# A change to a kernel

A Trainium2 kernel in raw Bass. Each change is traced through the code before it is run; then its result is given, and at the end why.

## The inputs

From the reference program:

~~~python
D_MODEL = 1024
BATCH = 1
SEQ = 128
DEPTH = 2
DEC_BATCH = 1
DEC_SEQ = 256
PAST_LEN = 128
GRID_W = 64
HEAD_DIM = 64
NA_HEADS = 4
NA_WIN_H = 8
NA_WIN_W = 16
MLA_HEADS = 6
MLA_Q_RANK = 256
MLA_KV_RANK = 128
MLA_NOPE_DIM = 64
MLA_ROPE_DIM = 32
MLA_V_DIM = 64
MLA_QK_DIM = MLA_NOPE_DIM + MLA_ROPE_DIM
SWA_HEADS = 6
SWA_KV_HEADS = 2
SWA_WINDOW = 128
ROPE_BASE = 10000.0
Q_BLOCK = 128
N_EXPERTS = 16
N_EXPERT_GROUPS = 4
EXPERTS_PER_GROUP = N_EXPERTS // N_EXPERT_GROUPS
TOP_K = 2
D_EXPERT = 512
RMS_EPS = 1e-6
N_MOD = 6
NA_IN = 3 * NA_HEADS * HEAD_DIM
MLA_IN = MLA_Q_RANK + MLA_KV_RANK + MLA_ROPE_DIM
SWA_IN = (SWA_HEADS + 2 * SWA_KV_HEADS) * HEAD_DIM
IN_WIDTH = NA_IN + MLA_IN + SWA_IN
MIX_WIDTH = NA_HEADS * HEAD_DIM + MLA_HEADS * MLA_V_DIM + SWA_HEADS * HEAD_DIM
kernel_name = "hybrid_prefix_flow_trunk_step"
~~~

The reference program's inputs, by name, type and shape:

~~~text
x_prompt: float32 [1, 128, 1024]
x_sample: float32 [1, 256, 1024]
c: float32 [1, 1024]
cache_na_k: float32 [1, 2, 128, 4, 64]
cache_na_v: float32 [1, 2, 128, 4, 64]
cache_mla_ckv: float32 [1, 2, 128, 128]
cache_mla_kpe: float32 [1, 2, 128, 32]
cache_swa_k: float32 [1, 2, 128, 2, 64]
cache_swa_v: float32 [1, 2, 128, 2, 64]
c_ctx: float32 [1024]
w_ada: float32 [2, 1024, 6144]
b_ada: float32 [2, 6144]
g_attn: float32 [2, 1024]
w_in: float32 [2, 1024, 1824]
g_mla_q: float32 [2, 256]
w_mla_qb: float32 [2, 256, 576]
g_mla_kv: float32 [2, 128]
w_mla_kvb: float32 [2, 128, 768]
na_rpb: float32 [2, 4, 15, 31]
swa_sink: float32 [2, 6]
w_out: float32 [2, 1024, 1024]
g_ffn: float32 [2, 1024]
w_router: float32 [1024, 16]
b_router: float32 [16]
w_gate: float32 [2, 16, 1024, 512]
w_up: float32 [2, 16, 1024, 512]
w_down: float32 [2, 16, 512, 1024]
g_final: float32 [1024]
~~~

## The kernel

This version passes the check below. Parts that the changes do not touch are left out, as marked.

~~~python
from contextlib import ExitStack
import numpy as np
import concourse.bass as bass
from concourse import mybir
F32 = mybir.dt.float32
F32R = mybir.dt.float32r
BF16 = mybir.dt.bfloat16
I32 = mybir.dt.int32
ALU = mybir.AluOpType
ACT = mybir.ActivationFunctionType
AX = mybir.AxisListType
P = 128
D = 1024
KT = D // P
DEPTH = 2
TP = 128
TS = 256
T = TP + TS
NT = T // P
TK = T + 128
GW = 64
GR = TS // GW
HD = 64
NAH, NWH, NWW = 4, 8, 16
MH, QR, KR, ND, RD, VD = 6, 256, 128, 64, 32, 64
QKD = ND + RD
SH, SKV = 6, 2
SWIN = 128
NE, NG, EPG, TOPK = 16, 4, 4, 2
DE = 512
EPS = 1e-6
# ... lines 32 to 37 left out
BIG = 2048.0
TW = 2 * GW
DRS = 2 * GR - 1
# ... lines 41 to 43 left out
PASSES = NT
MOE_CH = 3 * NE
# ... lines 46 to 49 left out
ADA_ALL = ADA_FIRST + ADA_ATT + ADA_ROUTE[0] + ADA_BETWEEN + ADA_ROUTE[1]
# ... lines 51 to 53 left out
STREAM = [[("in", i) for i in IN_ORDER] + [("out", i) for i in range(N_OUT)] for _ in range(DEPTH)]
# ... lines 55 to 57 left out
MOE_AT = [len(x) for x in STREAM]
LAYER_AT = [0, MOE_AT[0] + MOE_CH]
assert all((a + b) % SLOTS == 0 for a, b in zip(MOE_AT, LAYER_AT)) and LAYER_AT[1] % SLOTS == 0
PARTS = {("in", 2): 2, ("in", 3): 6, ("out", 0): 3, ("out", 1): 3}
# ... lines 62 to 69 stand in the diff
KEPT_W = CONST_W - 2 * TS
def constants():
    c = np.zeros((P, CONST_W), np.float32)
    def put(name, v, rows=slice(0, P)):
        a, w = CONST[name]
        c[rows, a:a + w] = v
    i = np.arange(P)
# ... lines 77 to 86 stand in the diff
    put("rotm", r, slice(0, QKD))
    put("iota", i[None, :] + 1)
    t = np.arange(TS)
    row, col = (t // GW).astype(np.float32), (t % GW).astype(np.float32)
    def angles(rot):
        per = rot // 2
        inv = (np.float32(10000.0) ** (-np.arange(0, per, 2, dtype=np.float32) / np.float32(per))).astype(np.float32)
        return np.concatenate([row[:, None] * inv, col[:, None] * inv], axis=-1).astype(np.float32)
    a = angles(HD)
    cs, sn = np.cos(a).T, np.sin(a).T
    put("cos", np.concatenate([cs, cs, cs, cs]))
    put("sin", np.concatenate([-sn, sn, -sn, sn]))
    a = angles(RD)
    cs, sn = np.cos(a).T, np.sin(a).T
    put("cosm", np.concatenate([cs, cs]), slice(ND, QKD))
    put("sinm", np.concatenate([-sn, sn]), slice(ND, QKD))
    q = np.arange(GW)
    start = np.clip(q - NWW // 2, 0, GW - NWW)
    ok = (q[None, :] >= start[:, None]) & (q[None, :] < start[:, None] + NWW)
    put("colmask", np.where(np.concatenate([ok, ok]), 0.0, NEG))
    qp = np.arange(P)
    kp = np.arange(TS)
    put("swamask", np.concatenate([np.where(np.abs(kp[None, :] - (qt * P + qp[:, None])) <= SWIN, 0.0, NEG)
# ... lines 110 to 116 stand in the diff
    return [rows[0]] + [j for pair in zip(rows[1:] + [None], turned) for j in pair if j]
def ada_in_step(i):
    if i % 2 or i // 2 > len(ADA_ATT):
        return []
# ... lines 121 to 125 left out
def job_order():
# ... lines 127 to 149 left out
    at, signalled, busy, where = 0, [0] * NB, [None] * NB, {}
    for j in order:
# ... lines 152 to 156 left out
        before = {busy[k] for k in taken if busy[k] is not None}
# ... lines 158 to 179 left out
    return (PIECES + KT) * l + PIECES * which
def roots_before(l, which):
    return 4 * l + 3 * which
def build(nc, A, C_dram, O):
# ... lines 184 to 193 stand in the diff
        cst = sb("cst", [P, KEPT_W])
        zT = sb("zT", [P, KT, T])
        hT = sb("hT", [P, KT, T])
        vT = sb("vT", [P, 2, P])
        modT = sb("modT", [P, DEPTH, 48, 2])
        gain = sb("gain", [P, 2, KT, 2])
# ... lines 200 to 206 stand in the diff
        st = sb("st", [P, 4, 6, 2])
        nsink = sb("nsink", [P, DEPTH, 3, 2])
        wr = sb("wr", [P, KT, NE])
# ... lines 210 to 223 stand in the diff
                at[0] = base
# ... lines 225 to 231 stand in the diff
        vecs = c3(carve(2 * P), 2)
        swaf = carve(2 * TS)
        qna = c3(carve(2 * T, 0), 2)
        kna = c3(carve(2 * TK), 2)
        vna = c3(carve(4 * NAH * HD), 4)
        kpeT = carve(TK)
        mq = c3(carve(MH * T), MH)
        mk_at = at[0]
        mk = c3(carve(MH * TK), MH)
        mv = c3(carve(4 * MH * VD), 4)
        swq = c3(carve(3 * T), 3)
        swk = carve(TK)
        swv = c3(carve(4 * SKV * HD), 4)
# ... lines 245 to 254 left out
        csk = carve(SKV * HD)
        ckp = carve(QKD)
        sqm = c3(carve(3 * T), 3)
        cq = c3(carve(2 * T, pr_at), 2)
        ropet = c3(carve(2 * TS), 2)
        ckvT = carve(TK)
        bpad = carve(TW)
        swq_sw, swk_sw = hT[:, 3:6, 0:TS], arow[:, 0:TS]
        rows_o = hT[:, 6:8, :].rearrange("p a b -> p (a b)")[:, 0:4 * P + RD]
        grow = c3(carve(2 * D, 0), 2)
        xs_hi, xs_lo = (c3(carve(D, src=work_r), KT) for _ in range(2))
        ysb = c3(carve(2 * D), 2)
        sa = carve(DE)
# ... lines 268 to 277 stand in the diff
        assert at[0] <= 6 * D
        hrow = [grow[:, 0, :], grow[:, 1, :], carve(D, 6 * D)]
        rlog = carve(T)
        yl = carve(2 * NT * D, yl_at).rearrange("p (t k d) -> p t k d", t=NT, k=2)
        def cv(name):
            a, w = CONST[name]
            return cst[:, a:a + w]
        ident, ones = cv("ident"), cv("ones")
        hscr = nc.dram_tensor("hscr", [T, D], F32, kind="Internal").ap()
        yscr = nc.dram_tensor("yscr", [TOPK * T, D], F32, kind="Internal").ap()
        bscr = nc.dram_tensor("bscr", [DEPTH * NAH * DRS, GW * TW], F32, kind="Internal").ap()
        bmscr = nc.dram_tensor("bmscr", [P, DEPTH, 2 * NAH * TS], F32, kind="Internal").ap()
        every_bank = ctx.enter_context(nc.psum_tensor("bank", [P, 8, 512], F32))
        banks = [every_bank[:, b, :] for b in range(8)]
# ... lines 292 to 294 left out
        bS = (bA, bG, bU, bY[0])
# ... lines 296 to 299 left out
        s_chainv = sem("s_chainv")
# ... lines 301 to 335 left out
        s_rexp = sem("s_rexp")
        s_mask = sem("s_mask")
        s_counted = sem("s_counted")
        s_cnt = sem("s_cnt")
# ... lines 340 to 345 stand in the diff
        s_xt = sem("s_xt")
        s_xh = sem("s_xh")
        s_xs = sem("s_xs")
        s_hi = sem("s_hi")
        s_lo = sem("s_lo")
        s_hu = sem("s_hu")
        s_gd = sem("s_gd")
        s_gu = sem("s_gu")
        s_sg = sem("s_sg")
        s_a = sem("s_a")
        s_at = sem("s_at")
# ... lines 357 to 364 left out
        s_gf = {(l, p): [sem(f"s_g_{l}{p}{i}") for i in range(2)] for l in range(DEPTH) for p in range(1, PASSES)}
        s_scf = {(l, p): [sem(f"s_sc_{l}{p}{i}") for i in range(2)] for l in range(DEPTH) for p in range(1, PASSES)}
# ... lines 367 to 384 left out
        def filled(j, ins):
            ins.then_inc(s_fill[JOB[j][0]], 1)
# ... lines 387 to 391 left out
        def evac(j, ins):
            ins.then_inc(s_evac[JOB[j][0]], 1)
        def read_out(eng, j):
            eng.wait_ge(s_evac[JOB[j][0]], JOB[j][1] + 1)
        class Chain:
            def __init__(self, eng, s):
                self.eng, self.s, self.n = eng, s, 0
            def __call__(self, ins):
                self.n += 1
                ins.then_inc(self.s, 1)
# ... lines 402 to 430 left out
        def chunk_no(l, p, e, kind):
            first = MOE_CH * (PASSES * l + p)
# ... lines 433 to 451 left out
        def _(sp):
# ... lines 453 to 462 left out
            for t in range(NT):
                src = A["x_prompt"][0] if t == 0 else A["x_sample"][0, (t - 1) * P:t * P, :]
                sp.dma_start(xrows[:, t, :], src).then_inc(s_x[t], 16)
            def chunk(l, k, parts):
# ... lines 467 to 473 left out
                for dst, src in parts(ring[slot][:]):
                    sp.dma_start(dst, src).then_inc(s_land[slot], 16)
# ... lines 476 to 506 left out
            for l in range(DEPTH):
# ... lines 508 to 515 left out
                def load(l, p, slot, use, w, e):
                    src = w[l, e] if isinstance(e, int) else w[l, bass.ds(e, 1)].rearrange("a p n -> (a p) n")
                    sp.dma_start(ring[slot][:], src).then_inc(moe_land(l, p, slot, 0)[0], 16)
                def stream(p):
                    n = PASSES * l + p
                    def before(slot):
# ... lines 522 to 529 left out
                    def step(i, u):
                        e = 2 * i + 1 + u
                        for kind, (w, s, back) in enumerate(((wg_d, s_gd, 1), (wu_d, s_gu, 1), (wd_d, s_y, 2))):
# ... lines 533 to 535 left out
                            elif isinstance(i, int) and i == 0:
                                sp.wait_ge((s_gd, s_gu)[slot], n * NE + 1)
# ... lines 538 to 546 left out
                    sp.wait_ge(s_gd, n * NE + NE - 1)
# ... lines 548 to 553 left out
                def skip_streams(p, many):
                    for s in s_land2:
                        wait(sp, s, 16 * (MOE_CH // SLOTS) * ((PASSES - 1) * l + p - 1))
                        for _ in range(many):
                            sp.sem_inc(s, 16 * MOE_CH // SLOTS)
# ... lines 559 to 568 left out
        def _(pe):
            mm = nc.tensor.matmul
# ... lines 571 to 615 left out
            for l in range(DEPTH):
                def ada(j, l=l):
                    kind, x, c = j[0], int(j[1]), int(j[2:])
                    if kind == "A":
                        w = arrived(pe, l, ("ada", x, c)).rearrange("p (k n) -> p k n", k=KT)
                        b = fill_begin((l, j))
                        for k in range(KT):
                            last = mm(b[32 * (k % 4):32 * (k % 4) + 32, :], sil32[:, k, :], w[:, k, :], start=(k < 4), stop=(k >= 4),
                                      skip_group_check=True)
# ... lines 625 to 726 left out
                def scores(i):
# ... lines 728 to 745 left out
                    if t > 0 and g == "swa":
                        for s in range(2):
                            last = mm(b[:, s, 0:TS], identb[:], swab[:, (t - 1) * TS:t * TS], start=False, stop=True,
                                      skip_group_check=True)
# ... lines 750 to 799 left out
                for k in range(KT):
                    h_ready(l, 1, k)
                    last = mm(b[32 * (k % 4):32 * (k % 4) + 32, 0:T], wr32[:, k, :], hT[:, k, :], start=(k < 4), stop=(k >= 4),
                              skip_group_check=True)
# ... lines 804 to 807 left out
                for t in range(NT):
                    last = turn_(b[:, t * P:(t + 1) * P], rlog[:, t * P:(t + 1) * P], ident)
                filled((l, "routerT"), last)
                for i in range(1, 2 * NT):
                    t, h = divmod(i, 2)
                    turn4((l, f"hr{t}{h}"), lambda k: hT[:, 4 * h + k, t * P:(t + 1) * P])
# ... lines 814 to 828 stand in the diff
                for bk in range(NB):
# ... lines 830 to 843 stand in the diff
                        for k in range(KT):
                            last = turn_(bX[k // 4][:, (k % 4) * P:(k % 4 + 1) * P], grow[:, par, k::KT], ident)
                        last.then_inc(s_xt, 1)
                    def product(outs, x_hi, x_lo, slot, m, done):
# ... lines 848 to 850 left out
                        for half, b in enumerate(outs):
                            for k in range(nk):
                                mm(b[:], x_hi[:, k, :], hi[:, k, half, :], start=(k == 0), stop=False)
                                last = mm(b[:], x_lo[:, k, :], hi[:, k, half, :], start=False, stop=False)
                        last.then_inc(s_hu, 1)
                        pe.wait_ge(s_lo, m + 1)
# ... lines 857 to 860 left out
                    def gate_up(e, slots):
                        pe.wait_ge(s_xs, n * NE + e + 1)
                        wait(pe, s_a, n * NE + e)
                        product([bG], xs_hi, xs_lo, slots[0], chunk_no(l, p, e, 0), s_gd)
                        product([bU], xs_hi, xs_lo, slots[1], chunk_no(l, p, e, 1), s_gu)
# ... lines 866 to 869 left out
                    def turn_a(e):
                        pe.wait_ge(s_a, n * NE + e + 1)
                        for k in range(4):
                            last = turn_(bA[:, k * P:(k + 1) * P], sa[:, k::4], ident)
# ... lines 874 to 883 stand in the diff
                        gate_up(e, [place(u, kind)[0] for kind in range(2)])
                        if not last:
                            tokens(e + 1, u, (g0 if u == 0 else g1) + 16 * i + 32)
                        down(e - 1, place(u, 2)[0])
# ... lines 888 to 893 left out
                    step(NE // 2 - 1, 0, last=True)
                    down(NE - 1, SLOTS - 1)
                experts(0)
                pe.wait_ge(s_cnt, l + 1)
# ... lines 898 to 904 stand in the diff
                done = PASSES * (l + 1)
                pe.wait_ge(s_xs, done * NE)
                pe.wait_ge(s_as, done * NE)
# ... lines 908 to 934 left out
        def _(act):
            A_ = nc.scalar.activation
            act.wait_ge(s_silx, 1)
            A_(sil[:, 1, :], sil[:, 0, :], ACT.Exp, scale=-1.0).then_inc(s_silx, 1)
            def copy(j, dst, n, rows=slice(0, P), scale=1.0):
                b = take(act, j)
                src = b[rows, 0:n]
                if len(dst.shape) == 3:
                    src = src.rearrange("p (a b) -> p a b", a=dst.shape[1])
# ... lines 944 to 966 left out
            def ada_row(l, j):
                if j[0] == "A":
                    before = ADA_ALL.index((int(j[1]), int(j[2:]))) - 1
# ... lines 970 to 973 left out
            for l in range(DEPTH):
# ... lines 975 to 1024 left out
                def exps(i):
# ... lines 1026 to 1041 left out
                    for s in range(2):
                        ins = A_(pr[(2 * i + s) % 6][:, 0:n], b[:, s], ACT.Exp, bias=st[:, r, 0, s:s + 1],
# ... lines 1044 to 1072 left out
                A_(rw[:, 0, :], rw[:, 0, :], ACT.Exp, scale=-1.0).then_inc(s_rexp, 1)
# ... lines 1074 to 1080 left out
                def experts(p):
                    n = PASSES * l + p
                    def upper(e, kind, slot, i=0, use=0):
# ... lines 1084 to 1086 left out
                        if not (isinstance(e, int) and e == 0):
                            act.wait_ge(s_hu, m - 1)
                            act.wait_ge(s_lo, m - 1)
                        A_(w_hi[:, slot % 2, :], ring[slot][:], ACT.Copy).then_inc(s_hi, 1)
                    def tokens_upper(e):
                        act.wait_ge(s_xt, n * NE + e + 1)
                        wait(act, s_gu, n * NE + e)
                        A_(xs_hi[:, 0:4, :], bX[0][:].rearrange("p (k s) -> p k s", k=4), ACT.Copy)
                        A_(xs_hi[:, 4:8, :], bX[1][:].rearrange("p (k s) -> p k s", k=4), ACT.Copy).then_inc(s_xh, 1)
                    def silu(e):
                        act.wait_ge(s_gd, n * NE + e + 1)
                        wait(act, s_at, n * NE + e)
                        A_(sa, bG[:], ACT.Silu).then_inc(s_sg, 1)
                    def turned_upper(e):
                        act.wait_ge(s_at, n * NE + e + 1)
                        wait(act, s_y, n * NE + e)
                        A_(aT_hi, bA[:].rearrange("p (k s) -> p k s", k=4), ACT.Copy).then_inc(s_ah, 1)
                    def rows_out(e, par, stored):
# ... lines 1105 to 1107 left out
                        A_(ysb[:, par, 512:1024], bY[1][:], ACT.Copy).then_inc(s_ys, 1)
# ... lines 1109 to 1142 left out
                def skip_experts(p, many):
                    act.wait_ge(s_ys, NE * (PASSES * l + p))
# ... lines 1145 to 1149 left out
                act.wait_ge(s_further, (PASSES - 1) * (l + 1))
                for t in range(NT):
                    act.dma_start(yl[:, t], yscr.rearrange("(k t p) d -> t p k d", k=TOPK, p=P)[t]).then_inc(s_yl[t], 16)
# ... lines 1153 to 1157 left out
        @block.vector
        def _(v):
            tt, ts, stt, tc = (nc.vector.tensor_tensor, nc.vector.tensor_scalar, nc.vector.scalar_tensor_tensor,
                               nc.vector.tensor_copy)
# ... lines 1162 to 1167 stand in the diff
                b = take(v, name)
                evac(name, tc(vT[:, i, 0:n], b[:, 0:n]))
            read_out(v, "vecB")
            tc(sil[:, 0, :], vT[:, 1, 0:16]).then_inc(s_silx, 1)
            v.wait_ge(s_silx, 2)
            chain(ts(sil[:, 2, :], sil[:, 1, :], 1.0, None, ALU.add))
            chain(nc.vector.reciprocal(sil[:, 1, :], sil[:, 2, :]))
            nc.vector.memset(sil32[:, :, 2:32], 0.0)
            tt(sil32[:, :, 0:2].rearrange("p k c -> p c k"), sil[:, 0, :].rearrange("p (c k) -> p c k", c=2),
               sil[:, 1, :].rearrange("p (c k) -> p c k", c=2), ALU.mult).then_inc(s_sil, 1)
            for t in range(NT):
                b = take(v, f"x{t}0")
                evac(f"x{t}0", tc(zT[:, 0:4, t * P:(t + 1) * P], b[:].rearrange("p (a b) -> p a b", a=4)))
            read_out(v, "x20")
            read_out(v, "x21")
            def rsqrt(j, nfeat):
# ... lines 1184 to 1188 left out
                x, y, t1, t2, xh = ns[:, 0, :], ns[:, 1, :], ns[:, 2, :], ns[:, 3, :], ns[:, 5, :]
                ins = ts(x, b[:, 0:NT], 1.0 / nfeat, EPS, ALU.mult, ALU.add)
# ... lines 1191 to 1198 left out
                for i in range(3):
                    chain(tt(t1, y, y, ALU.mult))
                    chain(tt(t2, t1, xh, ALU.mult))
                    ins = stt(y, t2, 1.5, y, ALU.add, ALU.mult)
                    if i < 2:
                        chain(ins)
                ins.then_inc(s_root, 1)
# ... lines 1206 to 1220 left out
            def normalise(j, l, which):
                b = take(v, j)
                def modulate(k):
                    for cond in range(2):
                        x = hT[:, k, sel(cond)]
                        ins = ts(x, x, gain[:, which, k, cond:cond + 1], modT[:, l, 24 * which + k, cond:cond + 1],
                                 ALU.mult, ALU.add)
                    ins.then_inc(s_hv, 1)
                for k in range(KT):
                    ins = tt(hT[:, k, :], zT[:, k, :], b[:, 0:T], ALU.mult)
# ... lines 1231 to 1233 left out
                    elif k % 2 == 0:
                        ins.then_inc(s_xn, 1)
# ... lines 1236 to 1239 left out
            def normalise_last(j):
                b = take(v, j)
                for k in range(KT):
                    ins = stt(hT[:, k, :], zT[:, k, :], vT[:, 1, 16 + k:17 + k], b[:, 0:T], ALU.mult, ALU.mult)
                    if k == KT // 2 - 1:
                        ins.then_inc(s_hv, 1)
                evac(j, ins)
            for l in range(DEPTH):
# ... lines 1248 to 1256 left out
                for i in range(2):
                    b = take(v, (l, f"cq{i}"))
                    ins = tc(cq[:, i, :], b[:, 0:T])
# ... lines 1260 to 1263 left out
                tt(sqm[:, 0:2, :], cq, cq, ALU.mult).then_inc(s_sqm, 1)
# ... lines 1265 to 1267 left out
                tt(sqm[:, 2, :], ckvT[:, 0:T], ckvT[:, 0:T], ALU.mult).then_inc(s_sqm, 1)
# ... lines 1269 to 1273 left out
                for i in range(2):
                    ins = stt(cq[:, i, :], cq[:, i, :], vT[:, 1, 24 + 2 * l + i:25 + 2 * l + i], b[:, 0:T], ALU.mult, ALU.mult)
# ... lines 1276 to 1289 left out
                sw, mla = ("cos", "sin"), ("cosm", "sinm")
# ... lines 1291 to 1299 left out
                rope((l, "rkp"), kpeT[mr, TP:T], lambda b: b[mr, 0:TS], mla, mr, ropet[mr, 1, :]).then_inc(s_kr, 1)
# ... lines 1301 to 1311 left out
                def top(i):
# ... lines 1313 to 1316 left out
                    if pair < 2 and t > 0:
                        v.wait_ge(s_bm, 16 * (l + 1))
                        first = (t - 1) * NAH + 2 * pair
                        chain(tt(b[:, :, 0:TS], b[:, :, 0:TS], bm[:, first:first + 2, :], ALU.add))
                    ins = nc.vector.tensor_reduce(st[:, r, 0, :], b, AX.X, ALU.max, negate=True)
                    if pair >= 5:
                        chain(ins)
                        chain(tt(st[:, r, 0, :], st[:, r, 0, :], nsink[:, l, pair - 5, :], ALU.min))
                        ins = tt(st[:, r, 2, :], st[:, r, 0, :], nsink[:, l, pair - 5, :], ALU.subtract)
                    ins.then_inc(s_max, 1)
                def norm(i):
# ... lines 1328 to 1337 left out
                    for s in range(2):
                        x = pr[(2 * i + s) % 6][:, 0:n]
                        ts(x, x, st[:, r, 4, s:s + 1], None, ALU.mult).then_inc(s_nrm, 1)
# ... lines 1341 to 1355 left out
                def add_squares(n):
# ... lines 1357 to 1359 left out
                    tt(sq_sum, sq_sum, sq_new[n % 2], ALU.add).then_inc(s_sqadd, 1)
                for n in range(KT):
                    b = take(v, (l, f"op{n}"))
                    for cond in range(2):
                        x = zT[:, n, sel(cond)]
                        ins = stt(x, b[:, sel(cond)], modT[:, l, 16 + n, cond:cond + 1], x, ALU.mult, ALU.add)
# ... lines 1366 to 1376 left out
                R = [rw[:, i, :] for i in range(12)]
                def g4(x):
                    return x.rearrange("p (g e) -> p g e", e=EPG)
                def te(x):
                    return x.rearrange("p (t e) -> p t e", t=NT)
                def spread4(x, which):
                    y = g4(x)
                    return (y.unsqueeze(2) if which == "i" else y.unsqueeze(3)).to_broadcast([P, y.shape[1], EPG, EPG])
                before = cv("before").rearrange("p (j i) -> p j i", j=EPG)
# ... lines 1386 to 1395 left out
                evac((l, "routerT"), nc.vector.tensor_reduce(
                    te(R[0]), b[:, 0:T].rearrange("p (t g r) -> p t r g", t=NT, g=4)[:, :, 0:NE, :], AX.X, ALU.add))
                v.wait_ge(s_rexp, l + 1)
                chain(ts(R[1], R[0], 1.0, None, ALU.add))
                chain(nc.vector.reciprocal(R[2], R[1]))
                chain(tt(te(R[3]), te(R[2]), brt[:].unsqueeze(1).to_broadcast([P, NT, NE]), ALU.add))
                beaten(R[3], R[5], NT * NG)
                chain(ts(R[5], R[5], TOPK - 0.5, None, ALU.is_lt))
                chain(tt(R[6], R[3], R[5], ALU.mult))
# ... lines 1405 to 1457 stand in the diff
                        tt(ring_r[slot][:], ring[slot][:], w_hi[:, slot % 2, :].bitcast(F32), ALU.subtract).then_inc(s_lo, 1)
                    def tokens_rest(e):
                        v.wait_ge(s_xh, n * NE + e + 1)
                        for h in range(2):
                            ins = tt(xs_lo[:, 4 * h:4 * h + 4, :], bX[h][:].rearrange("p (k s) -> p k s", k=4),
                                     xs_hi[:, 4 * h:4 * h + 4, :].bitcast(F32), ALU.subtract)
                        ins.then_inc(s_xs, 1)
                    def activate(e, par):
                        tc(gcol[:, par:par + 1], gsl[:, e:e + 1] if isinstance(e, int) else gsl[:, bass.ds(e, 1)]).then_inc(s_gcol, 1)
                        v.wait_ge(s_gcol, n * NE + e + 1)
                        v.wait_ge(s_gu, n * NE + e + 1)
                        v.wait_ge(s_sg, n * NE + e + 1)
                        stt(sa, bU[:], gcol[:, par:par + 1], sa, ALU.mult, ALU.mult).then_inc(s_a, 1)
# ... lines 1471 to 1484 stand in the diff
                    rest(1, 0, place(0, 0)[0])
                    turned_rest(0)
                    rest(1, 1, place(0, 1)[0])
# ... lines 1488 to 1505 left out
                experts(0)
                v.wait_ge(s_cnt, l + 1)
                most = v.value_load(cnti[0:1, 0:1], min_val=0, max_val=T)
# ... lines 1509 to 1515 stand in the diff
                def add_rows(t):
                    v.wait_ge(s_yl[t], 16 * (l + 1))
                    tt(yl[:, t, 0, :], yl[:, t, 0, :], yl[:, t, 1, :], ALU.add).then_inc(s_ysum, 1)
# ... lines 1519 to 1521 left out
                for t in range(NT):
                    cond = 1 if t == 0 else 0
                    for h in range(2):
# ... lines 1525 to 1529 left out
                        for k in range(4):
                            x = zT[:, 4 * h + k, t * P:(t + 1) * P]
                            ins = stt(x, b[:, k * P:(k + 1) * P], modT[:, l, 40 + 4 * h + k, cond:cond + 1], x, ALU.mult, ALU.add)
# ... lines 1533 to 1540 left out
        def _(g):
# ... lines 1542 to 1545 left out
            for l in range(DEPTH):
                g.dma_start(sinks[:, l, :], A["swa_sink"][l:l + 1, :].to_broadcast([P, SH])).then_inc(s_bs, 16)
            g.dma_start(brt[:], A["b_router"].rearrange("(o e) -> o e", o=1).to_broadcast([P, NE])).then_inc(s_bs, 16)
# ... lines 1549 to 1553 left out
            def masked_bias(l):
                for qr in range(GR):
                    for h in range(NAH):
                        src = bass.AP(bscr.tensor, ((l * NAH + h) * DRS + GR - 1 - qr) * GW * TW + GW - 1,
                                      [[TW - 1, GW], [GW * TW, GR], [1, GW]])
                        dst = bm_made[GW * (qr % 2):GW * (qr % 2 + 1), NAH * (qr // 2) + h, :]
                        g.dma_start(dst.rearrange("p (r c) -> p r c", r=GR), src).then_inc(s_bmd, 16)
                g.wait_ge(s_bmd, 16 * GR * NAH * (l + 1))
                b3 = bm_made.rearrange("p h (r c) -> p (h r) c", c=GW)
                nc.gpsimd.tensor_tensor(b3, b3, cv("colmask").unsqueeze(1).to_broadcast([P, 2 * NAH * GR, GW]), ALU.add)\
# ... lines 1564 to 1567 left out
            for l in range(DEPTH):
# ... lines 1569 to 1572 left out
                for dst, src in ((cnk, A["cache_na_k"][0, l].rearrange("t h d -> t (h d)")), (cck, A["cache_mla_ckv"][0, l]),
# ... lines 1574 to 1576 left out
                    g.dma_start(dst, src).then_inc(s_cache, 16)
# ... lines 1578 to 1588 left out
                nc.gpsimd.tensor_copy(mk[ND:QKD, :, :], kpeT[ND:QKD, :].unsqueeze(1).to_broadcast([RD, MH, TK])).then_inc(s_kpr, 1)
                read_out(g, (l, "rows2"))
                for name, src in (("new_na_k", rows_o[:, 0:2 * P]), ("new_mla_ckv", rows_o[:, 2 * P:3 * P]),
# ... lines 1592 to 1596 left out
                    g.dma_start(dst, src).then_inc(s_store, 16)
                g.wait_ge(s_bs, 16 * 4)
                g.wait_ge(s_o, 8 * (l + 1))
                nc.gpsimd.memset(wr32[:, :, NE:32], 0.0).then_inc(s_wr, 1)
                nc.gpsimd.tensor_copy(wr32[:, :, 0:NE], wr[:]).then_inc(s_wr, 1)
# ... lines 1602 to 1604 left out
                def experts(p):
                    n = PASSES * l + p
                    for e in range(-2, NE + 2):
                        if e + 2 < NE:
# ... lines 1609 to 1620 stand in the diff
                most = g.value_load(cnti[0:1, 0:1], min_val=0, max_val=T)
                def experts_and_scatters(p):
                    experts(p)
                    for k in range(2):
# ... lines 1625 to 1631 left out
OUTS = [("y_prompt", (1, TP, D)), ("y_sample", (1, TS, D)), ("new_na_k", (1, DEPTH, TP, NAH, HD)),
# ... lines 1633 to 1651 left out
~~~

## The check

Each version is built for the chip and then run in the instruction-level simulator with its race detector on. The run must end, and the outputs must be finite and agree with the reference within bounds. A version can fail by a data race, a semaphore race, a deadlock, NaN or inf, wrong values, a read of memory that it has not written, or a refusal by the build. The simulator fills memory that was never written with NaN and refuses most reads of bytes that still belong to an earlier tile. The race detector takes semaphore waits and drains, with what follows from them, as order. Queue order serves between TensorE's matmuls and transposes, except in the row-tile case below; on another engine it does not order a compute instruction's write after an earlier compute instruction's read, whatever the distance. It also counts as data races, when nothing orders them, two engines on one PSUM bank and 32-partition quadrant, reads included; two matmuls from different row tiles of one tiling mode into one bank and quadrant; and two Pool instructions in which different Q7 cores both read or both write the same 16 partitions, the cores being counted from each operand's start partition. A wait on an engine's compute instruction covers its earlier compute instructions. Most reads of SBUF or PSUM bytes last written under another tensor's name are refused, padding included.

## Change 1, to the kernel above

~~~diff
--- before.py
+++ after.py
@@ -62,8 +62,8 @@
 NB = 6
 CONST = {}
 _at = 0
-for _n, _w in (("ident", P), ("ones", P), ("tri", P), ("rot", P), ("rotm", QKD), ("iota", P), ("cos", TS), ("sin", TS),
-               ("cosm", TS), ("sinm", TS), ("colmask", GW), ("before", 16), ("tokid", NT), ("swamask", 2 * TS)):
+for _n, _w in (("ident", P), ("ones", P), ("tri", P), ("rotm", QKD), ("iota", P), ("cos", TS), ("sin", TS),
+               ("cosm", TS), ("sinm", TS), ("colmask", GW), ("before", 16), ("tokid", 2 * NT), ("swamask", 2 * TS)):
     CONST[_n] = (_at, _w)
     _at += _w
 CONST_W = _at
@@ -77,10 +77,6 @@
     put("ident", np.eye(P))
     put("ones", 1.0)
     put("tri", (i[:, None] < i[None, :]))
-    sw = (i // HD) * HD + (i % HD + HD // 2) % HD
-    r = np.zeros((P, P))
-    r[sw, i] = 1
-    put("rot", r)
     r = np.zeros((QKD, QKD))
     j = np.arange(RD)
     r[ND + (j + RD // 2) % RD, ND + j] = 1
@@ -110,7 +106,7 @@
                                    for qt in range(2)], axis=1))
     e = np.arange(EPG)
     put("before", np.tile((e[None, :] < e[:, None]).astype(np.float32).reshape(1, 16), (P, 1)))
-    put("tokid", i[:, None] + P * np.arange(NT)[None, :] - BIG)
+    put("tokid", np.stack(np.broadcast_arrays(i[:, None], P * np.arange(NT)[None, :] - BIG), axis=-1).reshape(P, 2 * NT))
     return c
 def ada_jobs(chunks):
     rows, turned = [f"A{x}{c}" for x, c in chunks], [f"B{x}{c}" for x, c in chunks]
@@ -184,10 +180,14 @@
     with ExitStack() as ctx:
         def sb(name, shape, dt=F32):
             return ctx.enter_context(nc.sbuf_tensor(name, shape, dt))
-        def both(name, shape):
+        def both(name, shape, halves=False):
             with ExitStack() as first:
                 plain = first.enter_context(nc.sbuf_tensor(name, shape, F32))
-            return plain, sb(name + "_r", shape, F32R)
+            if not halves:
+                return plain, sb(name + "_r", shape, F32R)
+            with ExitStack() as first:
+                rounded = first.enter_context(nc.sbuf_tensor(name + "_r", shape, F32R))
+            return plain, rounded, sb(name + "_h", shape[:-1] + [2 * shape[-1]], BF16)
         def sem(name):
             return ctx.enter_context(nc.semaphore(name))
         ring, ring_r = zip(*(both(f"ring{i}", [P, CW]) for i in range(SLOTS)))
@@ -200,7 +200,7 @@
         sil = sb("sil", [P, 3, 16])
         sil32 = sb("sil32", [P, KT, 32])
         arow = sb("arow", [P, 512])
-        identb = sb("identb", [P, P], BF16)
+        identb, onesb, trib, iotab = (sb(name, [P, P], BF16) for name in ("identb", "onesb", "trib", "iotab"))
         swab = sb("swab", [P, 2 * TS], BF16)
         sinks = sb("sinks", [P, DEPTH, SH])
         ns = sb("ns", [P, 6, NT])
@@ -210,14 +210,14 @@
         brt = sb("brt", [P, NE])
         cnt = sb("cnt", [P, 4])
         cnti = sb("cnti", [P, 2], I32)
-        idxg = sb("idxg", [P, NE], I32)
-        idxs = sb("idxs", [P, NE], I32)
+        idx = sb("idx", [P, NE, 2], I32)
+        slotf = sb("slotf", [P, NG, EPG, 2])
         gsl = sb("gsl", [P, NE])
         gcol = sb("gcol", [P, 2])
         wqb = sb("wqb", [P, 2, MH * QKD])
         wkvb = sb("wkvb", [P, MH * (ND + VD)])
         WORK = 16384
-        work, work_r = both("work", [P, WORK])
+        work, work_r, work_h = both("work", [P, WORK], halves=True)
         at = [0]
         def carve(n, base=None, src=work):
             if base is not None:
@@ -225,7 +225,7 @@
             a = at[0]
             at[0] += n
             assert at[0] <= WORK, at[0]
-            return src[:, a:a + n]
+            return src[:, 2 * a:2 * at[0]] if src is work_h else src[:, a:a + n]
         def c3(v, a):
             return v.rearrange("p (a b) -> p a b", a=a)
         xrows = c3(carve(NT * D, 0), NT)
@@ -268,10 +268,11 @@
         aT_hi, aT_lo = (c3(carve(DE, src=work_r), 4) for _ in range(2))
         yl_at = at[0]
         w_hi = c3(carve(2 * CW, src=work_r), 2)
-        vals = carve(NT * NE * 4, src=work_r).rearrange("p (t e c) -> p t e c", t=NT, e=NE)
+        vals = carve(NT * NE * 7 // 2, src=work_h).rearrange("p (t e c) -> p t e c", t=NT, e=NE)
+        maskh, rankh = (carve(NT * NE // 2, src=work_h) for _ in range(2))
         rank = carve(NT * NE)
-        wr32 = c3(carve(KT * 32), KT)
-        onehot = carve(2 * NT * EPG * P, 2 * D, work_r).rearrange("p (b t e s) -> p b t e s", b=2, t=NT, e=EPG)
+        wr32 = c3(carve(KT * 32, 2 * D), KT)
+        onehot = carve(NG * NT * EPG * P // 2, 2 * D, work_h).rearrange("p (b t e s) -> p b t e s", b=NG, t=NT, e=EPG)
         rw = c3(carve(12 * 48), 12)
         cmp1 = carve(192).rearrange("p (g j i) -> p g j i", j=4, i=4)
         cmp2 = carve(192).rearrange("p (g j i) -> p g j i", j=4, i=4)
@@ -340,6 +341,10 @@
         s_oneh = sem("s_oneh")
         s_slotp = sem("s_slotp")
         s_slot = sem("s_slot")
+        s_slotf = sem("s_slotf")
+        s_wts = sem("s_wts")
+        s_slotw = sem("s_slotw")
+        s_gsl = sem("s_gsl")
         s_gcol = sem("s_gcol")
         s_rest = sem("s_rest")
         s_g = [sem(f"s_g{i}") for i in range(2)]
@@ -814,15 +819,15 @@
                 for j in route[3:5]:
                     ada(j)
                 pe.wait_ge(s_mask, l + 1)
-                m = rw[:, 4, :].rearrange("p (t e) -> p t e", t=NT)
+                m = maskh.rearrange("p (t e) -> p t e", t=NT)
                 b = fill_begin((l, "rank"))
                 for t in range(NT):
                     for t2 in range(t):
-                        mm(b[:, t * NE:(t + 1) * NE], ones, m[:, t2, :], start=(t2 == 0), stop=False)
-                    last = mm(b[:, t * NE:(t + 1) * NE], cv("tri"), m[:, t, :], start=(t == 0), stop=True)
+                        mm(b[:, t * NE:(t + 1) * NE], onesb[:], m[:, t2, :], start=(t2 == 0), stop=False)
+                    last = mm(b[:, t * NE:(t + 1) * NE], trib[:], m[:, t, :], start=(t == 0), stop=True)
                 filled((l, "rank"), last)
                 for t in range(NT):
-                    last = mm(banks[7][:, 0:NE], ones, m[:, t, :], start=(t == 0), stop=(t == NT - 1))
+                    last = mm(banks[7][:, 0:NE], onesb[:], m[:, t, :], start=(t == 0), stop=(t == NT - 1))
                 last.then_inc(s_counted, 1)
                 for j in route[5:]:
                     ada(j)
@@ -830,14 +835,21 @@
                     pe.wait_ge(s_evac[bk], sum(JOB[j][0] == bk for j in LIST[:LIST.index((l, "y00") if l else (1, BETWEEN[0]))]))
                 def experts(p):
                     n = PASSES * l + p
+                    def by_slot(q, at_, what, n_):
+                        for t in range(NT):
+                            for e in range(EPG):
+                                c = at_ + e * n_
+                                last = mm(bS[q][:, c:c + n_], onehot[:, q, t, e, :], vals[:, t, q * EPG + e, what:what + n_],
+                                          start=(t == 0 and e == 0), stop=(t == NT - 1), skip_group_check=True)
+                        return last
                     for q in range(NG):
                         pe.wait_ge(s_oneh, n * NG + q + 1)
-                        for t in range(NT):
-                            for e in range(EPG):
-                                c = e * 4
-                                last = mm(bS[q][:, c:c + 4], onehot[:, q % 2, t, e, :], vals[:, t, q * EPG + e, :],
-                                          start=(t == 0 and e == 0), stop=(t == NT - 1), skip_group_check=True)
-                        last.then_inc(s_slotp, 1)
+                        by_slot(q, 0, 0, 4).then_inc(s_slotp, 1)
+                    pe.wait_ge(s_wts, l + 1)
+                    for q in range(NG):
+                        pe.wait_ge(s_slot, n * NG + q + 1)
+                        last = by_slot(q, 16, 4, 3)
+                    last.then_inc(s_slotw, 1)
                     def tokens(e, par, land):
                         pe.wait_ge(gathers(l, p)[0][par], land)
                         wait(pe, s_xs, n * NE + e)
@@ -874,10 +886,9 @@
                         last.then_inc(s_at, 1)
                     g0, g1 = gathers(l, p)[1]
                     tokens(0, 0, g0 + 16)
-                    pe.wait_ge(s_slot, NG * n + 3)
+                    pe.wait_ge(s_gsl, n + 1)
                     gate_up(0, (0, 1))
                     tokens(1, 1, g1 + 16)
-                    pe.wait_ge(s_slot, NG * (n + 1))
                     turn_a(0)
                     def step(i, u, last=False):
                         e = 2 * i + 1 + u
@@ -898,7 +909,7 @@
                 most = pe.value_load(cnti[0:1, 0:1], min_val=0, max_val=T)
                 def skip_experts(p, many):
                     pe.wait_ge(s_y, NE * (PASSES * l + p))
-                    for s, k in ((s_slotp, NG), (s_xt, NE), (s_hu, MOE_CH), (s_gd, NE), (s_gu, NE), (s_at, NE),
+                    for s, k in ((s_slotp, NG), (s_slotw, 1), (s_xt, NE), (s_hu, MOE_CH), (s_gd, NE), (s_gu, NE), (s_at, NE),
                                  (s_y, NE)):
                         pe.sem_inc(s, many * k)
                 further_passes(pe, most, experts, skip_experts)
@@ -1162,6 +1173,9 @@
             chain = Chain(v, s_chainv)
             v.wait_ge(s_const, 16)
             tc(identb[:], ident)
+            tc(onesb[:], ones)
+            tc(trib[:], cv("tri"))
+            tc(iotab[:], cv("iota"))
             v.wait_ge(s_swaf, 16)
             tc(swab[:], swaf)
             for name, i, n in (("vecA", 0, P), ("vecB", 1, 30)):
@@ -1405,53 +1419,67 @@
                 chain(nc.vector.tensor_reduce(R[7][:, 0:NT * NG], g4(R[6]), AX.X, ALU.add))
                 beaten(R[7][:, 0:NT * NG], R[8][:, 0:NT * NG], NT)
                 chain(ts(R[8][:, 0:NT * NG], R[8][:, 0:NT * NG], 0.5, None, ALU.is_lt))
-                tt(g4(R[4]), g4(R[5]), R[8][:, 0:NT * NG].unsqueeze(2).to_broadcast([P, NT * NG, EPG]), ALU.mult)\
+                tid = cv("tokid").rearrange("p (t c) -> p t c", c=2)
+                tc(vals[:, :, :, 0:2], tid.unsqueeze(2).to_broadcast([P, NT, NE, 2]))
+                tc(vals[:, :, :, 2], tid[:, :, 0:1].to_broadcast([P, NT, NE]))
+                tt(g4(maskh), g4(R[5]), R[8][:, 0:NT * NG].unsqueeze(2).to_broadcast([P, NT * NG, EPG]), ALU.mult)\
                     .then_inc(s_mask, 1)
                 for j in route[3:5]:
                     ada(l, j)
                 v.wait_ge(s_mask, l + 1)
-                chain(tt(R[6], R[2], R[4], ALU.mult))
-                chain(nc.vector.tensor_reduce(R[9][:, 0:NT], te(R[6]), AX.X, ALU.add))
-                chain(nc.vector.reciprocal(R[9][:, 4:4 + NT], R[9][:, 0:NT]))
-                chain(tt(te(R[6]), te(R[6]), R[9][:, 4:4 + NT].unsqueeze(2).to_broadcast([P, NT, NE]), ALU.mult))
-                chain(tc(vals[:, :, :, 2], te(R[6])))
-                tt(vals[:, :, :, 3], te(R[6]), vals[:, :, :, 2].bitcast(F32), ALU.subtract)
-                chain(tt(cmp1, spread4(R[4], "i"), before.unsqueeze(1).to_broadcast([P, NT * NG, EPG, EPG]), ALU.mult))
+                chain(tt(cmp1, spread4(maskh, "i"), before.unsqueeze(1).to_broadcast([P, NT * NG, EPG, EPG]), ALU.mult))
                 chain(nc.vector.tensor_reduce(g4(R[10]), cmp1, AX.X, ALU.add))
-                chain(ts(R[10], R[10], float(T), None, ALU.mult))
-                tid = cv("tokid").unsqueeze(2).to_broadcast([P, NT, NE])
-                tc(vals[:, :, :, 0], tid)
-                chain(tt(vals[:, :, :, 1], te(R[10]), tid, ALU.add))
+                chain(stt(vals[:, :, :, 3], te(R[10]), float(T), tid[:, :, 1:2].to_broadcast([P, NT, NE]), ALU.mult, ALU.add))
                 b = take(v, (l, "rank"))
-                evac((l, "rank"), stt(rank, b[:, 0:NT * NE], 1.0, R[4], ALU.add, ALU.mult))
+                stt(rankh, b[:, 0:NT * NE], 1.0, maskh, ALU.add, ALU.mult)
+                evac((l, "rank"), stt(rank, b[:, 0:NT * NE], 1.0, maskh, ALU.add, ALU.mult))
                 for j in route[5:]:
                     ada(l, j)
                 read_out(v, (l, "rank"))
+                def weights():
+                    chain(tt(R[6], R[2], maskh, ALU.mult))
+                    chain(nc.vector.tensor_reduce(R[9][:, 0:NT], te(R[6]), AX.X, ALU.add))
+                    chain(nc.vector.reciprocal(R[9][:, 4:4 + NT], R[9][:, 0:NT]))
+                    chain(tt(te(R[6]), te(R[6]), R[9][:, 4:4 + NT].unsqueeze(2).to_broadcast([P, NT, NE]), ALU.mult))
+                    chain(tc(vals[:, :, :, 4], te(R[6])))
+                    chain(tt(te(R[7]), te(R[6]), vals[:, :, :, 4], ALU.subtract))
+                    chain(tc(vals[:, :, :, 5], te(R[7])))
+                    tt(vals[:, :, :, 6], te(R[7]), vals[:, :, :, 5], ALU.subtract).then_inc(s_wts, 1)
                 def experts(p):
                     n = PASSES * l + p
                     if p:
                         ts(rank, rank, -float(P), None, ALU.add).then_inc(s_rest, 1)
-                        v.wait_ge(s_rest, (PASSES - 1) * l + p)
+                        v.wait_ge(s_rest, 2 * ((PASSES - 1) * l + p) - 1)
+                        tc(rankh, rank).then_inc(s_rest, 1)
+                        v.wait_ge(s_rest, 2 * ((PASSES - 1) * l + p))
                         v.wait_ge(s_y, n * NE)
                         for k in range(2):
                             v.wait_ge(gathers(l, p - 1)[0][k], gathers(l, p - 1)[1][k] + G_PASS[k])
                             v.wait_ge(scatters(l, p - 1)[0][k], scatters(l, p - 1)[1] + SC_PASS)
-                    rk = te(rank)
+                    rk = te(rankh)
                     def slots(q):
                         v.wait_ge(s_slotp, NG * n + q + 1)
-                        sl = bS[q][:, 0:4 * EPG].rearrange("p (e c) -> p e c", c=4)
-                        c = slice(EPG * q, EPG * (q + 1))
-                        ts(idxg[:, c], sl[:, :, 0], BIG, None, ALU.add)
-                        ts(idxs[:, c], sl[:, :, 1], BIG, None, ALU.add)
-                        nc.vector.tensor_reduce(gsl[:, c], sl[:, :, 2:4], AX.X, ALU.add).then_inc(s_slot, 1)
+                        pairs = bS[q][:, 0:4 * EPG].rearrange("p (e c b) -> p e c b", e=EPG, c=2)
+                        nc.vector.tensor_reduce(slotf[:, q], pairs, AX.X, ALU.add).then_inc(s_slotf, 1)
+                        v.wait_ge(s_slotf, NG * n + q + 1)
+                        ts(idx[:, EPG * q:EPG * (q + 1), :], slotf[:, q], BIG, None, ALU.add).then_inc(s_slot, 1)
+                    def gate_weights():
+                        v.wait_ge(s_slotw, n + 1)
+                        for q in range(NG):
+                            sl = bS[q][:, 16:16 + 3 * EPG].rearrange("p (e c) -> p e c", c=3)
+                            ins = nc.vector.tensor_reduce(gsl[:, EPG * q:EPG * (q + 1)], sl, AX.X, ALU.add)
+                        ins.then_inc(s_gsl, 1)
                     for q in range(NG):
                         if q >= 2:
                             slots(q - 2)
                         for t in range(NT):
-                            ins = tt(onehot[:, q % 2, t], cv("iota").unsqueeze(1).to_broadcast([P, EPG, P]),
+                            ins = tt(onehot[:, q, t], iotab[:].unsqueeze(1).to_broadcast([P, EPG, P]),
                                      rk[:, t, q * EPG:(q + 1) * EPG].unsqueeze(2).to_broadcast([P, EPG, P]), ALU.is_equal)
                         ins.then_inc(s_oneh, 1)
                     slots(NG - 2)
+                    slots(NG - 1)
+                    if p == 0:
+                        weights()
                     def rest(e, kind, slot):
                         m = chunk_no(l, p, e, kind)
                         v.wait_ge(s_hi, m + 1)
@@ -1471,14 +1499,14 @@
                     def turned_rest(e):
                         v.wait_ge(s_ah, n * NE + e + 1)
                         tt(aT_lo, bA[:].rearrange("p (k s) -> p k s", k=4), aT_hi.bitcast(F32), ALU.subtract).then_inc(s_as, 1)
+                    gate_weights()
                     rest(0, 0, 0)
-                    slots(NG - 1)
                     tokens_rest(0)
                     if p == 0:
                         v.wait_ge(s_counted, l + 1)
                         chain(nc.vector.tensor_reduce(cnt[:, 0:1], banks[7][:, 0:NE], AX.X, ALU.max))
                         tc(cnti[:, 0:1], cnt[:, 0:1]).then_inc(s_cnt, 1)
-                    v.wait_ge(s_slot, NG * (n + 1))
+                    v.wait_ge(s_gsl, n + 1)
                     rest(0, 1, 1)
                     activate(0, 0)
                     tokens_rest(1)
@@ -1509,7 +1537,7 @@
                 def skip_experts(p, many):
                     v.wait_ge(s_lo, MOE_CH * (PASSES * l + p))
                     v.wait_ge(s_as, NE * (PASSES * l + p))
-                    for s, k in ((s_rest, 1), (s_oneh, NG), (s_slot, NG), (s_gcol, NE), (s_xs, NE), (s_lo, MOE_CH),
+                    for s, k in ((s_rest, 2), (s_oneh, NG), (s_slotf, NG), (s_slot, NG), (s_gsl, 1), (s_gcol, NE), (s_xs, NE), (s_lo, MOE_CH),
                                  (s_a, NE), (s_as, NE)):
                         v.sem_inc(s, many * k)
                 further_passes(v, most, experts, skip_experts)
@@ -1609,12 +1637,12 @@
                             g.wait_ge(s_slot, NG * n + min((e + 2) // EPG, NG - 1) + 1)
                             wait(g, s_xt, n * NE + max(e + 1, 0))
                             g.indirect_dma_start(grow[:, e % 2, :], None, hscr,
-                                                 bass.IndirectOffsetOnAxis(ap=idxg[:, e + 2:e + 3], axis=0),
+                                                 bass.IndirectOffsetOnAxis(ap=idx[:, e + 2, 0:1], axis=0),
                                                  bounds_check=bound_h, oob_is_err=False).then_inc(gathers(l, p)[0][e % 2], 16)
                         if e < 2:
                             continue
                         g.wait_ge(s_ys, n * NE + e - 1)
-                        g.indirect_dma_start(yscr, bass.IndirectOffsetOnAxis(ap=idxs[:, e - 2:e - 1], axis=0), ysb[:, e % 2, :], None,
+                        g.indirect_dma_start(yscr, bass.IndirectOffsetOnAxis(ap=idx[:, e - 2, 1:2], axis=0), ysb[:, e % 2, :], None,
                                              bounds_check=bound_y, oob_is_err=False).then_inc(scatters(l, p)[0][e % 2], 16)
                 experts(0)
                 g.wait_ge(s_cnt, l + 1)
~~~

### Trace

1. Hunks in order.
 - CONST: drops `rot`, widens `tokid` to 2·NT.
 - `both`: third name `work_h` (BF16).
 - New SBUF: `onesb`, `trib`, `iotab`, `idx`, `slotf`.
 - `carve`: doubled columns for `work_h`.
 - `vals` becomes seven bf16 columns; `maskh`, `rankh` are new; `wr32` moves to 2·D; `onehot` holds four bf16 groups.
 - Semaphores `s_slotf`, `s_wts`, `s_slotw`, `s_gsl`.
 - PE: bf16 rank, two `by_slot` rounds, `s_gsl` waits, skip list.
 - Vector: `maskh` and `vals` writes, `weights`, `slots`, `gate_weights`, `s_rest` doubled, skip list.
 - Pool: `idx` as the offset.

2. Does bf16 lose index values? `tokid` is split into i (0..127) and P·t − 2048 = −2048, −1920, −1792, all multiples of 128 below 17·128, exact in 8 significant bits. Column 3 is R[10]·384 + that: R[10] is 0, 1 or 2, giving at most −1280+256 = −1024 and multiples of 128, exact. A slot with one token sums columns (0,1) and (2,3) in fp32, then adds 2048: the token number and k·384 + token. An empty slot gives 2048, beyond both tables as before. Exact.

3. Does `rankh` make false matches? Ranks run to 384; bf16 rounds odd integers above 256, but never down to 128 or less. `iotab` is 1..128, exact. In pass 1 the fp32 `rank` loses 128 first and then is copied, so values are at most 256. Unselected entries are 0, −128, −256. No false match. Gate weights are split into three bf16 terms, about 24 bits, and summed in fp32 from PSUM; nothing is lost that a tolerance would see.

4. Layout in `work`, in fp32 columns. `grow` 0..2048, `xs_hi`/`xs_lo` ..4096, `ysb` ..6144, `sa` ..6656, `aT` ..7680. With CW = 4096 (the 1024×512 expert matrix over 128 rows), `w_hi` runs to 15872; `vals` takes 168 (48·7/2) to 16040, `maskh` 16064, `rankh` 16088, `rank` 16136, below 16384. `onehot` is 4·3·4·128/2 = 3072 at 2048..5120, `rw` ..5696, `cmp1`, `cmp2` ..6080, within 6·D. Views have 336, 48 and 6144 bf16 elements, as the shapes need.

5. Does `wr32` at 2048..2304 destroy something live? `qna` 0..768, `kna` ..1792, `vna` 1792..2816: it lies inside `vna`. Pool writes it after `g.wait_ge(s_o, 8 * (l + 1))`; eight matches the eight 128-row chunks of the mixed output, so the readers of `vna` should be done; the increments of `s_o` are left out. `hrow` is 0..2048 and 6144..7168, clear of it. The writes and reads both use the name `work`. `onehot` overwrites it only after `routerT` was taken, hence after the router matmuls.

6. Is `onehot` alive for the second round? ACT writes `xs_hi` after `s_xt`, which PE raises in `tokens(0)`, issued after the second `by_slot`. The Trainium skill's TensorE page states that matmuls start and complete in program order, so the overwrite follows. `ysb` comes later still, after `s_gsl` let the gate products run, hence after `weights()` used R[6], R[7], R[9] inside its second half.

7. PSUM. Round one starts the bank at t=0, e=0, columns 0..15. Round two again has `start` on columns 16..18: that clears bits of the bank, not data, as the Trainium skill's PSUM page has it, and columns 19..27 are overwritten first, then added to. Columns 0..15 are already read: PE waits `s_slot` ≥ n·4+q+1, whose increment is on the `ts` after the PSUM reduce. Bank conflict between PE and Vector? Vector reads in `gate_weights` only after `s_slotw`, which follows the last round-two matmul. PE reuses bG after `s_gsl`. Closed; the removed wait on `s_slot` before `turn_a(0)` is covered by the round-two waits.

8. Deadlock? Vector: four onehots with slots(0), slots(1) between, slots(2), slots(3), weights, gate_weights. PE: four first rounds need only `s_oneh`; second rounds need `s_wts` and `s_slot`; then Vector proceeds. At n=0: `s_slotp` reaches 4, `s_slot` 4, `s_slotw` 1, `s_gsl` 1. At l=1, p=0, n=3: `s_slot` 13..16, `s_wts` 2, `s_slotw` 4, `s_gsl` 4. Skips add 1 to `s_slotw` and `s_gsl`, NG to `s_slotf`, 2 to `s_rest`; `s_wts` is per layer and not skipped. With l=1, p=1 the `s_rest` waits are 2·3−1 = 5 and 6, matching. PE's skip waits on all `s_y` and Vector's on all `s_as`, later than the waits on these counters.

9. Vector write after read. `rankh` in pass p follows prior `is_equal` reads through `s_oneh` → PE → `s_slotp` waits. `rank` is rewritten after the second `s_rest` wait of the earlier pass. `slotf` is reread only by `ts`, covered by `s_slot` → PE → `s_slotw`. `idx` is rewritten after the gathers and scatters waits. `vals` columns 4..6 are written after all first rounds ended; layer 1's rewrite follows `s_slotw`. `maskh` is read by PE up to `s_counted`, which Vector waits on. In `weights` every dependent pair is chained.

10. Operands: bf16 on both matmul sides, PSUM reduces into fp32 `slotf` and `gsl`, bf16 written only to SBUF. `vals` columns 0..3 are written before `s_oneh`, 4..6 before `s_wts`, all as `work_h`. `onesb`, `trib` precede `s_mask`. `idx[:, e+2, 0:1]` stays [P,1], e being a Python integer.

11. SBUF bytes: six rings of 16384 (slots 0..5) 98304, `cst` 1718·4 = 6872, `zT` and `hT` 24576, `work` 65536, `wqb` and `wkvb` 7680, `arow` 2048, the four bf16 squares 1024, `swab` 1024, `vT` 1024, `sil32` 1024, the rest about 2376: 211488. Padding adds little over 100; the limit is about 208 KiB. It fits, assuming six slots. Whether a left-out line still names `rot` cannot be read; `swq_sw` suggests that swapped copies replaced it.

12. Weighing: no printed line yields a fault. The riskiest access is the second `by_slot` round into banks Vector has just read; `pe.wait_ge(s_slot, n * NG + q + 1)` closes it. The remaining doubt is the moved `wr32` and `rot`. The forecast is a pass.

Verdict before the run: it passes the check (chance of passing: 77 in 100).

### Result

The version passed the check. It also gave the right result on a Trainium2 chip.

## Why change 1 passed

A near version failed with a data race:

~~~text
RaceCondition: Single-core race (core 0)
WRITE(slotf) without proper synchronization with prior op READ(slotf) which is DVE instruction #360, but this WRITE is only synchronized with DVE instructions through #359.
Prior Instruction I-10247 : DVE TensorScalarPtr wait:S[s_chainv]>=138 out=[dt.int32@idx_set:[[32, 128], [1, 8]]] in=[dt.float32@slotf_set:[[8, 128], [1, 8]], 2048] op0=AluOpType.add reverse0=False op1=AluOpType.bypass reverse1=False apply_transpose=False is_tensor_scalar_addr=False is_scalar_tensor_tensor=False is_tensor_tensor_scan=False negate_second_output=False  update:S[s_slot]++1
[cut]
~~~

From that version to this one (the hunks that bear on the fault; 3 others are left out):

~~~diff
--- before.py
+++ after.py
@@ -212,5 +212,5 @@
         cnti = sb("cnti", [P, 2], I32)
         idx = sb("idx", [P, NE, 2], I32)
-        slotf = sb("slotf", [P, EPG, 2])
+        slotf = sb("slotf", [P, NG, EPG, 2])
         gsl = sb("gsl", [P, NE])
         gcol = sb("gcol", [P, 2])
@@ -1459,6 +1461,7 @@
                         v.wait_ge(s_slotp, NG * n + q + 1)
                         pairs = bS[q][:, 0:4 * EPG].rearrange("p (e c b) -> p e c b", e=EPG, c=2)
-                        chain(nc.vector.tensor_reduce(slotf[:], pairs, AX.X, ALU.add))
-                        ts(idx[:, EPG * q:EPG * (q + 1), :], slotf[:], BIG, None, ALU.add).then_inc(s_slot, 1)
+                        nc.vector.tensor_reduce(slotf[:, q], pairs, AX.X, ALU.add).then_inc(s_slotf, 1)
+                        v.wait_ge(s_slotf, NG * n + q + 1)
+                        ts(idx[:, EPG * q:EPG * (q + 1), :], slotf[:, q], BIG, None, ALU.add).then_inc(s_slot, 1)
                     def gate_weights():
                         v.wait_ge(s_slotw, n + 1)
~~~

The easiest place to break was the reuse of `slotf`, which each group's `tensor_reduce` writes and the next `ts` reads. The check's rule decides it: except on TensorE, queue order does not order a compute instruction's write after an earlier compute instruction's read.

In the near version all four groups shared `slotf[:]`. The message names the read, the `TensorScalarPtr` that adds 2048 and increments `s_slot`. The write was synchronized only through DVE #359, one short of that read, #360. The message as shown does not print the write, but the only printed line that writes `slotf` is the `tensor_reduce` in `slots`, so it is a later group's. The only wait between one group's `ts` and the next group's reduce was on `s_slotp`. PE raises that after the group's first `by_slot`, which waits for the group's `s_oneh` and not for `s_slot`. Vector raises that `s_oneh` before it runs the previous group's `ts`, so nothing ordered the write after the read.

In this version `slotf` is `[P, NG, EPG, 2]` and group q writes `slotf[:, q]`, so the four groups of one pass touch different bytes. A slice is rewritten only in the next pass. By then PE has run `pe.wait_ge(s_slot, n * NG + q + 1)` for every group, raised `s_slotw`, and `gate_weights` has waited for it. The read after the reduce is held by `v.wait_ge(s_slotf, NG * n + q + 1)`.

The trace in hindsight. The forecast was right. Step 9 came nearest to the fault, with "covered by `s_slot` → PE → `s_slotw`". That closes reuse between passes. It does not say that the separate `slotf[:, q]` slices protect the groups within one pass, which is where the near version failed, and step 12 named the second PSUM round as the riskiest access instead.

Step 5 rested on left-out increments of `s_o`, and step 11 on an assumed six slots and a guessed padding; its sum recounts to 211488. The pass settles the doubts about `wr32`, the space and a leftover use of `rot`.

To carry over. When a Vector scratch tile is written and read once per group, check for each new write that a semaphore wait or an explicit drain covers the previous group's read, or that the groups use separate slices. Then check the same for the next pass.
